# A change to a kernel

A Trainium2 kernel in Tile. Each change is traced through the code before it is run; then its result is given, and at the end why.

## The inputs

From the reference program:

~~~python
D_MODEL = 1024
BATCH = 1
SEQ = 512
DEPTH = 1
GRID_W = 64
CTX_LEN = 256
EPS = 1e-6
MIX_WIDTH = D_MODEL
MLA_HEADS = 8
MLA_NOPE = 64
MLA_ROPE = 32
MLA_V = 64
MLA_Q_RANK = 256
MLA_KV_RANK = 128
MLA_WIDTH = MLA_HEADS * MLA_V
LRU_WIDTH = MIX_WIDTH - MLA_WIDTH
LRU_BLOCKS = 8
LRU_BLOCK = LRU_WIDTH // LRU_BLOCKS
CONV_W = 4
CONV_LEFT = 2
RG_C = 8.0
ROPE_BASE = 10000.0
ROPE_AXIS = MLA_ROPE // 2
ATTN_SCALE = (MLA_NOPE + MLA_ROPE) ** -0.5
Q_BLOCK = 128
COL_Q = 0
COL_KV = COL_Q + MLA_Q_RANK
COL_KR = COL_KV + MLA_KV_RANK
COL_LRU_X = COL_KR + MLA_ROPE
COL_LRU_G = COL_LRU_X + LRU_WIDTH
IN_COLS = COL_LRU_G + LRU_WIDTH
N_EXPERTS = 64
TOP_K = 8
N_GROUPS = 8
TOPK_GROUPS = 4
EXPERT_FF = 256
SHARED_FF = 256
ROUTED_SCALE = 2.5
DISPATCH_BLOCK = 256
kernel_name = "hymba_mla_rglru_moe_dit_layer"
~~~

The reference program's inputs, by name, type and shape:

~~~text
x: float32 [1, 512, 1024]
c: float32 [1, 1024]
ctx: float32 [1, 256, 1024]
c_ctx: float32 [1024]
w_mod: float32 [1, 1024, 6144]
b_mod: float32 [1, 6144]
norm_mix_g: float32 [1, 1024]
w_in: float32 [1, 1024, 1440]
q_norm_g: float32 [1, 256]
w_q_up: float32 [1, 256, 768]
kv_norm_g: float32 [1, 128]
w_kv_up: float32 [1, 128, 1024]
conv_w: float32 [1, 4, 512]
conv_b: float32 [1, 512]
lru_w_a: float32 [1, 2, 8, 64, 64]
lru_b_a: float32 [1, 2, 512]
lru_w_x: float32 [1, 2, 8, 64, 64]
lru_b_x: float32 [1, 2, 512]
lru_lambda: float32 [1, 2, 512]
w_out: float32 [1, 1024, 1024]
norm_ffn_g: float32 [1, 1024]
router_w: float32 [1, 1024, 64]
router_bias: float32 [1, 64]
exp_w_gate: float32 [1, 64, 1024, 256]
exp_w_up: float32 [1, 64, 1024, 256]
exp_w_down: float32 [1, 64, 256, 1024]
sh_w_gate: float32 [1, 1024, 256]
sh_w_up: float32 [1, 1024, 256]
sh_w_down: float32 [1, 256, 1024]
final_norm_g: float32 [1024]
~~~

## The kernel

This version passes the check below. Parts that the changes do not touch are left out, as marked.

~~~python
from contextlib import ExitStack
import concourse.bass as bass
import concourse.tile as tile
from concourse import mybir
from concourse.bass import ds
from concourse.masks import make_identity
F32 = mybir.dt.float32
F32R = mybir.dt.float32r
BF = mybir.dt.bfloat16
I32 = mybir.dt.int32
AF = mybir.ActivationFunctionType
OP = mybir.AluOpType
AX = mybir.AxisListType
PSUM = bass.MemoryType.PSUM
DRAM = bass.MemoryType.DRAM
P = 128
D = 1024
KT = D // P
S = 512
SC = 256
ST = S + SC
NT = S // P
NTA = ST // P
H = 8
NOPE = 64
ROPE = 32
DQK = NOPE + ROPE
QR = 256
KVR = 128
C_KV = QR
C_KR = QR + KVR
C_LX = C_KR + ROPE
LW = 512
C_LG = C_LX + LW
LT = LW // P
E = 64
TOPK = 8
FF = 256
EPS = 1e-6
SCALE = DQK ** -0.5
ROUTED_SCALE = 2.5
CONV_W = 4
GC = (2.0 / 3.141592653589793) ** 0.5
XP = 2 + S + 1 + 2 + SC + 1
UL = XP - 3
UC0 = S + 3
NF = 3
CAPS = ([(128, 128), (128, 64, 32), (128, 64), (128, 32), (128, 29), (128, 20), (128, 13), (128,), (128,), (123,),
         (118,), (113,), (108,), (105,), (64, 32), (64, 32), (64, 31), (64, 29), (64, 27), (64, 26), (64, 24), (64, 23),
         (64, 21), (64, 20), (64, 18), (64, 16), (64, 14), (64, 12), (64, 10), (64, 9)]
        + [(n,) for n in (64, 64, 64, 64, 64, 63, 62, 60, 59, 58, 56, 55, 54, 52, 51, 49, 48, 47, 46, 44, 43, 41, 39,
                          32, 32, 32, 32, 32, 30, 27, 24)] + [(128,)] * NF)
CAPS = [sum(32 if n <= 32 else 64 if n <= 64 else 128 for n in c) for c in CAPS]
NOV = 96
PRI = {
    "fout": 630, "frs": 500, "fsq": 290, "gates_ew": -152, "gates_pe": 133, "lgp": -2, "mod1": 1926,
    "norm1": -105, "norm2": 270, "prep_k": 1088, "prep_q": 812, "qproj": -26, "rope": -235,
    "scan": -1327, "sgu": -27, "small_params": -378, "smul": -125, "split_q": -98, "stage_at": 165,
    "stage_down": 809, "stage_gather": 80, "stage_sel": -470, "stage_trans": 58, "upd": 60, "vproj": 590
}
ENG = {
    "aT": "A", "asq": "D", "fx0": "D", "fx1": "D", "fx2": "P", "fx3": "P", "g0.h": "A", "g0.l": "P",
    "g1.h": "A", "g1.l": "D", "g2.h": "D", "g2.l": "P", "g3.h": "P", "g3.l": "P", "gw.h": "P",
    "gw.l": "P", "h2": "D", "h2T": "A", "hm": "P", "ht0": "D", "ht1": "A", "kr0.h": "P", "kr0.l": "P",
    "kr1.h": "D", "kr1.l": "P", "krh": "A", "krl": "D", "kvn.h": "A", "kvn.l": "D", "l0.h": "A",
    "l0.l": "D", "l1.h": "D", "l1.l": "P", "l2.h": "D", "l2.l": "P", "l3.h": "P", "l3.l": "P",
    "lg1": "P", "lg2": "D", "pk": "A", "pt0": "A", "pt1": "A", "qf": "A", "qn.h": "D", "qn.l": "P",
    "qr": "P", "qr0": "D", "rs": "D", "sT": "A", "sb": "D", "sgT": "A", "sq.h": "A", "sq.l": "D",
    "tb": "D", "u.h": "D", "u.l": "D", "vs": "A", "wk.h": "A", "wk.l": "D", "wkv.h": "P", "wkv.l": "P",
# ... lines 70 to 80 stand in the diff
FAR = 4096
def rope_tables():
    import numpy as np
    n = np.arange(S)
    pos = np.stack([n // 64, n % 64], axis=0).astype(np.float32)
    inv = (np.float32(10000.0) ** (-np.arange(0, 16, 2, dtype=np.float32) / np.float32(16))).astype(np.float32)
    t = np.zeros((64, S), np.float32)
    for a in range(2):
        for half in range(2):
            for j in range(8):
                ang = pos[a] * inv[j]
                r = a * 16 + half * 8 + j
                t[r] = np.cos(ang)
                t[32 + r] = np.sin(ang) * (1.0 if half else -1.0)
    return t
def tile_kernel(tc, x, c, ctx, c_ctx, w_mod, b_mod, norm_mix_g, w_in, q_norm_g, w_q_up, kv_norm_g, w_kv_up,
                conv_w, conv_b, lru_w_a, lru_b_a, lru_w_x, lru_b_x, lru_lambda, w_out, norm_ffn_g,
                router_w, router_bias, exp_w_gate, exp_w_up, exp_w_down, sh_w_gate, sh_w_up, sh_w_down,
                final_norm_g, rope_t, out, caps=None, dbg=None):
    nc = tc.nc
    caps = CAPS if caps is None else caps
    dbg = dbg or {}
    root = ExitStack()
    root.enter_context(tc.manual_schedule(engines={mybir.EngineType.SP}))
    PE, ACT, DVE, POOL, SP = nc.tensor, nc.scalar, nc.vector, nc.gpsimd, nc.sync
    cst = root.enter_context(tc.tile_pool(name="cst", bufs=1))
    dram = root.enter_context(tc.tile_pool(name="dram", bufs=1, space=DRAM))
    h2d = dram.tile([S, D], F32, name="h2d")
    acc = dram.tile([S + P, D], F32, name="acc")
    yd = dram.tile([S * TOPK, D], F32, name="yd")
    def pick(name, default):
        return {"A": ACT, "D": DVE, "P": POOL}[ENG.get(name, default)]
    def cp(name, default, dst, src):
        e = pick(name, default)
        (e.copy if e is ACT else e.tensor_copy)(dst, src)
    def after(ins, other, reason):
        tc.add_manual_dep(ins, other.name, mybir.DependencyInfo(mybir.DependencyClass.Sync, mybir.DependencyReason.DATA),
                          reason=reason)
    def prio(name):
        def deco(f):
            def g(*args, **kw):
                off = PRI.get(name, 0)
                if not off:
                    return f(*args, **kw)
                with tc.high_priority(offset=off):
                    return f(*args, **kw)
            return g
        return deco
    def dump(name, sb, view=None):
        if name in dbg:
            SP.dma_start(dbg[name] if view is None else view(dbg[name]), sb)
    ident = cst.tile([P, P], F32, name="ident")
    make_identity(nc, ident)
    ones = cst.tile([P, P], F32, name="ones")
    DVE.memset(ones, 1.0)
    def rsqrt(pool, dst, src, n, name):
        t = pool.tile([P, n], I32, name=name + "i", bufs=1)
        DVE.tensor_scalar(t, src.bitcast(I32), 1, None, op0=OP.logical_shift_right)
        t2 = pool.tile([P, n], I32, name=name + "j", bufs=1)
        DVE.tensor_scalar(t2, t, -1.0, float(0x5F3759DF), op0=OP.mult, op1=OP.add)
        y = t2.bitcast(F32)
        a = pool.tile([P, n], F32, name=name + "a", bufs=1)
        b = pool.tile([P, n], F32, name=name + "b", bufs=1)
        for it in range(3):
            DVE.tensor_tensor(a, y, y, op=OP.mult)
            DVE.scalar_tensor_tensor(b, a, -0.5, src, op0=OP.mult, op1=OP.mult)
            o = dst
            DVE.scalar_tensor_tensor(o, b, 1.5, y, op0=OP.add, op1=OP.mult)
            y = o
    st_K, st_B, st_A, st_H, st_L, st_P = (ExitStack() for _ in range(6))
    cs2 = st_K.enter_context(tc.tile_pool(name="cs2", bufs=1))
    tab = cs2.tile([P, S], F32, name="tab")
    prow = tab[:, 0:P]
    pcol = cs2.tile([P, 64], F32, name="pcol")
    POOL.memset(prow[0:64], 0.0)
    r0 = 0
    col = {}
    for nm, src, n in (("gmix", norm_mix_g[0].rearrange("(k p) -> k p", p=P), 8),
                       ("qg", q_norm_g[0].rearrange("(k p) -> k p", p=P), 2),
                       ("kvg", kv_norm_g[0].rearrange("(k p) -> k p", p=P), 1),
# ... lines 161 to 184 left out
    DVE.tensor_scalar(cth, cth, 0.5, 0.5, op0=OP.mult, op1=OP.add)
# ... lines 186 to 191 left out
    ps = st_P.enter_context(tc.tile_pool(name="psm", bufs=1, space=PSUM))
    pK = st_K.enter_context(tc.tile_pool(name="pK", bufs=1))
# ... lines 194 to 198 left out
    pB = st_B.enter_context(tc.tile_pool(name="pB", bufs=1))
    pA = st_A.enter_context(tc.tile_pool(name="pA", bufs=1))
    hH = pA.tile([P, KT, ST], F32R, name="hH")
    hL = pA.tile([P, KT, ST], F32R, name="hL")
    pH = st_H.enter_context(tc.tile_pool(name="pH", bufs=1))
# ... lines 204 to 211 left out
    def split(hi, lo, src, name):
        cp(name + ".h", "A", hi, src)
        pick(name + ".l", "D").tensor_tensor(lo, src, hi.bitcast(F32), op=OP.subtract)
# ... lines 215 to 305 left out
    def mm3(p, wt, k, first, last, lat=True, cx=True):
        hv, lv = wt
        for i, (w, m) in enumerate(((hv, hH), (hv, hL), (lv, hH))):
            st, sp = first and i == 0, last and i == 2
# ... lines 310 to 366 left out
    pZ = st_Z.enter_context(tc.tile_pool(name="pZ", bufs=1, side="right"))
    pL = st_L.enter_context(tc.tile_pool(name="pL", bufs=1, side="right"))
# ... lines 369 to 418 left out
    def small_params():
# ... lines 420 to 423 left out
        DVE.tensor_scalar(sm[0], sm[1], 2.0, None, op0=OP.add)
        DVE.reciprocal(sm[2], sm[0])
        DVE.tensor_tensor(sm[0], sm[1], sm[2], op=OP.mult)
        DVE.tensor_tensor(sm[1], sm[0], sm[0], op=OP.mult)
# ... lines 428 to 430 left out
        DVE.scalar_tensor_tensor(sm[2], sm[2], 1.0, sm[0], op0=OP.add, op1=OP.mult)
        DVE.tensor_scalar(sm[3], lam, -1.0, 0.0, op0=OP.mult, op1=OP.max)
        DVE.scalar_tensor_tensor(sm[3], sm[2], 2.0, sm[3], op0=OP.mult, op1=OP.add)
        DVE.tensor_scalar(spp, sm[3], 4.0, None, op0=OP.mult)
# ... lines 435 to 446 left out
    A, B, W = {}, {}, {}
# ... lines 448 to 472 left out
    def gates_ew(i, d, zs):
# ... lines 474 to 483 left out
        DVE.scalar_tensor_tensor(tx, tx, 1.0, us[i], op0=OP.add, op1=OP.mult)
        DVE.scalar_tensor_tensor(w, w, 1.0, ta, op0=OP.add, op1=OP.mult)
        A[i, d], W[i, d], B[i, d] = a, w, tx
# ... lines 487 to 490 left out
    def scan(i, d):
        a, b = A[i, d], B[i, d]
# ... lines 493 to 534 left out
    wg = wtile(C4, 0, "g0")
# ... lines 536 to 559 left out
        DVE.scalar_tensor_tensor(x_, h_, 1.0, x_, op0=OP.add, op1=OP.mult)
# ... lines 561 to 628 left out
    pT = st_T.enter_context(tc.tile_pool(name="pT", bufs=1))
# ... lines 630 to 638 left out
    def vproj(t):
# ... lines 640 to 642 left out
        cp("vs", "A", vsb[:, t].rearrange("p h d -> p (h d)"), p[:, 0:512])
    @prio("prep_kr")
    def prep_kr(i):
        for hh in range(2):
            cp("krh", "A", kHt[i][64:96, hh, :], krF[64:96, :])
            pick("krl", "D").tensor_tensor(kLt[i][64:96, hh, :], krF[64:96, :], kHt[i][64:96, hh, :].bitcast(F32), op=OP.subtract)
    @prio("prep_k")
    def prep_k(i, cx, p):
# ... lines 651 to 654 left out
        for hh in range(2):
            pv_ = p[64 * hh:64 * hh + 64, 0:c1 - c0]
            cp("pk", "A", kh[0:64, hh, c0:c1], pv_)
            DVE.tensor_tensor(kl[0:64, hh, c0:c1], pv_, kh[0:64, hh, c0:c1].bitcast(F32), op=OP.subtract)
    @prio("prep_q")
    def prep_q(i, hh, p, qf, rt, eng):
# ... lines 661 to 664 left out
        cp("qf", "A", qf, p)
        eng.tensor_tensor(rt[64:96, :], qf[64:96, :], tab[64:96, :], op=OP.mult)
        eng.tensor_tensor(qf[64:96, :], qf[96:128, :], tab[96:128, :], op=OP.mult)
        eng.tensor_tensor(qf[64:96, :], qf[64:96, :], rt[64:96, :], op=OP.add)
# ... lines 669 to 702 left out
    ps = st_P.enter_context(tc.tile_pool(name="psa", bufs=1, space=PSUM))
    pT2 = st_T2.enter_context(tc.tile_pool(name="pT2", bufs=1))
# ... lines 705 to 725 left out
        pm = pT2.tile([P, ST], F32, tag="P", name="P", bufs=2)
# ... lines 727 to 729 left out
    def scale(u):
        DVE.reciprocal(SM[u][:, 1:2], SM[u][:, 1:2])
        DVE.tensor_scalar(Pm[u], Pm[u], SM[u][:, 1:2], None, op0=OP.mult)
    @prio("trans")
    def trans(u):
        pt = pT2.tile([P, NTA, P], F32, tag="PT", name="PT", bufs=3)
        for hf in range(2):
# ... lines 737 to 741 left out
            cp(f"pt{hf}", "A", o, p[:, 0:3 * P])
# ... lines 743 to 761 left out
    for n, u in enumerate(units):
# ... lines 763 to 773 left out
        elif n == LT:
# ... lines 775 to 778 left out
            pW0 = root.enter_context(tc.tile_pool(name="pW0", bufs=1, side="right"))
            yH = pW0.tile([P, KT, S], F32R, tag="g0", name="yH")
# ... lines 781 to 801 left out
    pW1 = root.enter_context(tc.tile_pool(name="pW1", bufs=1, side="right"))
# ... lines 803 to 816 left out
    ps = st_X.enter_context(tc.tile_pool(name="pso", bufs=1, space=PSUM))
# ... lines 818 to 823 left out
    pW2 = root.enter_context(tc.tile_pool(name="pW2", bufs=1, side="right"))
    pR = root.enter_context(tc.tile_pool(name="pR", bufs=1))
    pE = root.enter_context(tc.tile_pool(name="pE", bufs=1))
    pO = st_O.enter_context(tc.tile_pool(name="pO", bufs=1))
# ... lines 828 to 830 left out
        return pE.tile([P, n], F32, tag=tag, name=name, bufs=b)
# ... lines 832 to 857 left out
    g2b = pR.tile([P, D], F32, name="g2b")
    brd(g2b, 6)
    jj = pR.tile([P, 8, 8], F32, name="jj")
    POOL.iota(jj, pattern=[[-1, 8], [1, 8]], base=0, channel_multiplier=0, allow_small_or_imprecise_dtypes=True)
    POOL.tensor_scalar(jj, jj, 0.0, None, op0=OP.is_lt)
    jj32 = pR.tile([P, NT, 8, 8], F32, name="jj32")
    POOL.tensor_copy(jj32, jj[:, None].to_broadcast([P, NT, 8, 8]))
    onb = pR.tile([P, P], BF, name="onb")
    POOL.memset(onb, 1.0)
    ltri = pR.tile([P, P], BF, name="ltri")
    POOL.memset(ltri, 1.0)
    POOL.affine_select(out=ltri, in_=ltri, pattern=[[1, P]], compare_op=OP.is_gt, fill=0.0, base=0, channel_multiplier=-1)
    ir = pR.tile([P, P], F32, name="ir")
    POOL.iota(ir, pattern=[[1, P]], base=0, channel_multiplier=0, allow_small_or_imprecise_dtypes=True)
    ic = pR.tile([P, 1], F32, name="ic")
    POOL.iota(ic, pattern=[[0, 1]], base=0, channel_multiplier=1, allow_small_or_imprecise_dtypes=True)
    isf = pR.tile([P, E], F32, name="isf")
    POOL.tensor_scalar(isf, ir[:, 0:E], float(NF), None, op0=OP.is_ge)
    spad = pR.tile([P, 1], F32, name="spad")
    POOL.tensor_scalar(spad, ic, float(S), None, op0=OP.add)
    icf = pR.tile([P, 1], F32, name="icf")
    POOL.tensor_scalar(icf, ic, float(NF), None, op0=OP.is_ge)
    posR = pR.tile([P, NT, E], F32, name="posR")
    V = pR.tile([P, NT, E, 7], BF, name="V")
# ... lines 882 to 909 left out
    DVE.scalar_tensor_tensor(A2, A2, 1.0, gfb, op0=OP.add, op1=OP.mult)
# ... lines 911 to 930 left out
    def tr2(t):
# ... lines 932 to 934 left out
        cp("h2T", "A", h2T[:, :, t * P:(t + 1) * P], p.rearrange("p (k t) -> p k t", k=KT))
# ... lines 936 to 959 left out
    order = ORDER
    GS, DS, NW = (5, 0, 1, 4, 2, 3), (0, 1, 2, 3, 4, 5), 6
# ... lines 962 to 978 left out
    blocks, at = [], 0
    for n, r in enumerate(order):
        if n >= E - LATE:
            assert caps[r] <= P
            at = 0
        for u in range(0, caps[r], 32):
            if at % P == 0:
                b = Blk()
                b.q, b.units, b.dyn, b.late = len(blocks), [], None, False
                blocks.append(b)
            blocks[-1].units.append((n, r, u))
            at += 32
    for b in blocks:
        ns = [u[0] for u in b.units]
        w = 128 if len(set(ns)) == 1 else 64 if len(ns) == 4 and ns[0] == ns[1] and ns[2] == ns[3] else 32
        b.tiles = [(c, min(w, 32 * len(ns) - c)) + b.units[c // 32] for c in range(0, 32 * len(ns), w)]
# ... lines 995 to 1001 left out
    for b in blocks[-LATE:]:
        b.late = True
    loads, seen, last = [], set(), {}
    for b in blocks:
# ... lines 1006 to 1008 left out
        for u in b.units:
            last[u[0]] = b.q
    loads = loads[:2 * NW] + sorted(loads[2 * NW:], key=lambda z: (z[2], z[1] == "d"))
    XS = NX - NW
# ... lines 1013 to 1025 left out
    def load_upto(m):
        while loads:
            n, what, _ = loads[0]
            r = order[n]
            if n > m or r < E - NF and "routed" not in state or n >= NW and last[prev[n]] > state[what]:
                return
            loads.pop(0)
            if n not in eid:
                eid[n] = r - (E - NF) if r >= E - NF else SP.value_load(eids[0:1, r:r + 1], min_val=0, max_val=E - 1)
# ... lines 1035 to 1051 left out
    st_M = ExitStack()
    st_M.enter_context(tc.manual_schedule(engines={mybir.EngineType.PE}))
# ... lines 1054 to 1062 left out
    DVE.tensor_scalar(scr, scr, 0.5, 0.5, op0=OP.mult, op1=OP.add)
# ... lines 1064 to 1071 left out
    DVE.tensor_reduce(m1, selg, axis=AX.X, op=OP.max)
    DVE.tensor_tensor(eq, selg, m1[:, :, None].to_broadcast(G), op=OP.is_equal)
    DVE.scalar_tensor_tensor(se, eq, -1e30, selg, op0=OP.mult, op1=OP.add)
    DVE.tensor_reduce(m2, se, axis=AX.X, op=OP.max)
    DVE.tensor_reduce(cn, eq, axis=AX.X, op=OP.add)
    DVE.tensor_scalar(cn, cn, 1.5, -1e30, op0=OP.is_lt, op1=OP.mult)
    DVE.tensor_tensor(cn, cn, m1, op=OP.add)
    DVE.tensor_tensor(m2, m2, cn, op=OP.max)
    DVE.tensor_tensor(m1, m1, m2, op=OP.add)
# ... lines 1081 to 1086 left out
    DVE.tensor_tensor(gt, gi, go, op=OP.is_gt)
    DVE.tensor_tensor(ge, gi, go, op=OP.is_equal)
    DVE.tensor_tensor(ge, ge, jj32, op=OP.mult)
    DVE.tensor_tensor(gt, gt, ge, op=OP.add)
    DVE.tensor_reduce(cn, eq, axis=AX.X, op=OP.add)
# ... lines 1092 to 1096 left out
        DVE.max(out=m8[:, t, :], in_=sel[:, t, :])
        DVE.match_replace(out=rep[:, t, :], in_to_replace=m8[:, t, :], in_values=sel[:, t, :], imm_value=-3e38)
    ch = pO.tile(T4, BF, name="ch")
    DVE.tensor_tensor(ch, sel, rep, op=OP.not_equal)
# ... lines 1101 to 1107 left out
    key = pO.tile([P, E], F32, name="key")
    kc = pR.tile([P, 4], F32, name="kc")
    DVE.tensor_scalar(key[0:E], pcn[0:E, 0:E], 64.0, 64.0, op0=OP.mult, op1=OP.add)
    DVE.tensor_copy(kc[0:E, 1:2], pcn[0:E, E:E + 1])
    DVE.tensor_tensor(key[0:E], key[0:E], isf[0:E], op=OP.mult)
    DVE.tensor_scalar(kc[0:E, 0:1], kc[0:E, 1:2], 64.0, 64.0, op0=OP.mult, op1=OP.add)
    DVE.tensor_tensor(key[0:E], key[0:E], ir[0:E, 0:E], op=OP.subtract)
    DVE.scalar_tensor_tensor(kc[0:E, 0:1], kc[0:E, 0:1], icf[0:E], ic[0:E], op0=OP.mult, op1=OP.subtract)
    DVE.tensor_scalar(key[0:E], key[0:E], kc[0:E, 0:1], None, op0=OP.is_gt)
    DVE.tensor_reduce(kc[0:E, 2:3], key[0:E], axis=AX.X, op=OP.add)
    perm = pR.tile([P, E], F32, name="perm")
# ... lines 1119 to 1121 left out
    eids = pR.tile([1, E], I32, name="eids")
    DVE.tensor_copy(eids, pe_[0:1, 0:E])
    dump("eids", eids)
    state["routed"] = True
    load_upto(NF)
    ws = se.rearrange("p (t g) j -> p t (g j)", t=NT)
    wsum = pO.tile([P, NT], F32, name="wsum")
    DVE.tensor_tensor(ws, ch, scr, op=OP.mult)
    DVE.tensor_reduce(wsum, ws, axis=AX.X, op=OP.add)
    DVE.reciprocal(wsum, wsum)
    DVE.tensor_scalar(wsum, wsum, ROUTED_SCALE, None, op0=OP.mult)
    DVE.tensor_tensor(ws, ws, wsum[:, :, None].to_broadcast(T4), op=OP.mult)
    ppos = pn("ppos")
    for t in range(NT):
        for t2 in range(t + 1):
            PE.matmul(ppos[:, t * E:(t + 1) * E], ltri if t2 == t else onb, ch[:, t2, :], start=(t2 == 0), stop=(t2 == t))
    pm1 = eq.rearrange("p (t g) j -> p t (g j)", t=NT)
    DVE.scalar_tensor_tensor(pm1.rearrange("p t e -> p (t e)"), ppos[:, 0:NT * E], 1.0,
                             ch.rearrange("p t e -> p (t e)"), op0=OP.add, op1=OP.mult)
    sgu(2, 4, 6)
    sTs = []
    for src in (pm1, ws):
        p = pn("ptr")
        for t in range(NT):
            PE.transpose(p[0:E, t * P:(t + 1) * P], src[:, t, :], ident)
        sTs.append(et("sv", "sT"))
        cp("sT", "A", sTs[-1][0:E, :], p[0:E, :])
    sgu(2, 6, 8)
    def ranked(sT):
        p = pn("ppr")
        for t in range(NT):
            PE.matmul(p[:, t * E:(t + 1) * E], sT[0:E, t * P:(t + 1) * P], perm[0:E], start=True, stop=True)
        return p[:, 0:NT * E].rearrange("p (t e) -> p t e", t=NT)
    def tables(pw_):
        DVE.tensor_scalar(rep, posR, 0.5, None, op0=OP.is_ge)
        cnt = et("sv", "cnt")[:, 0:NT * E]
        for t in range(NT):
            DVE.tensor_tensor_scan(cnt[:, t * E:(t + 1) * E], ones[:, 0:E], rep[:, t, :], 0.0, op0=OP.mult, op1=OP.add)
        DVE.tensor_scalar(V[:, :, :, 3], cnt.rearrange("p (t e) -> p t e", t=NT), -1.0, None, op0=OP.add)
        DVE.tensor_copy(V[:, :, :, 4], pw_)
        DVE.tensor_tensor(rep, pw_, V[:, :, :, 4], op=OP.subtract)
        DVE.tensor_copy(V[:, :, :, 5], rep)
        DVE.tensor_tensor(rep, rep, V[:, :, :, 5], op=OP.subtract)
        DVE.tensor_copy(V[:, :, :, 6], rep)
    pse = None
    @prio("stage_sel")
    def stage_sel(b):
        b.sv = sv = pE.tile([P, NT, P], BF, tag="svb", name="sv", bufs=2)
        if b.rows < P:
            DVE.memset(sv, 0.0)
        for c, w, n, r, u in b.runs:
            col_ = posR[:, :, r] if b.dyn is None else b.dyn[0]
            DVE.tensor_tensor(sv[:, :, c:c + w], iot[:, u:u + w][:, None, :].to_broadcast([P, NT, w]),
                              col_[:, :, None].to_broadcast([P, NT, w]), op=OP.is_equal)
    yw = []
    @prio("stage_gather")
    def stage_gather(b, p=None, c0=0, c1=7):
        if p is None:
            p = pse.tile([P, 512], F32, tag="ix", name="ix", bufs=1)
        for c, w, n, r, u in b.tiles:
            for t in range(NT):
                v = V[:, t, r, c0:c1] if b.dyn is None else b.dyn[1][:, t, :]
                PE.matmul(p[c:c + w, c0:c1], b.sv[:, t, c:c + w], v, start=(t == 0), stop=(t == NT - 1))
        m = b.rows
        if c0 == 0:
            b.tk = tk = pE.tile([P, 1], F32, tag="t1", name="t1", bufs=4)
            b.ix = pE.tile([P, 1], I32, tag="bix", name="bix", bufs=8)
            DVE.tensor_reduce(tk[0:m], p[0:m, 0:3], axis=AX.X, op=OP.add)
            DVE.tensor_scalar(b.ix[0:m], tk[0:m], float(FAR), None, op0=OP.add)
            b.hg = et("hg", "hg")
            POOL.indirect_dma_start(out=b.hg[0:m], out_offset=None, in_=h2d,
                                    in_offset=bass.IndirectOffsetOnAxis(ap=b.ix[0:m, :1], axis=0),
                                    bounds_check=S - 1, oob_is_err=False)
        if c1 == 7:
            b.w = pE.tile([P, 1], F32, tag="bw", name="bw", bufs=8)
            b.iy = pE.tile([P, 1], I32, tag="biy", name="biy", bufs=8)
            if b.late:
                DVE.tensor_scalar(b.iy[0:m], b.tk[0:m], float(FAR), spad[0:m], op0=OP.add, op1=OP.min)
            else:
                t2 = pE.tile([P, 1], F32, tag="t2", name="t2", bufs=2)
                DVE.scalar_tensor_tensor(t2[0:m], b.tk[0:m], float(TOPK), p[0:m, 3:4], op0=OP.mult, op1=OP.add)
# ... lines 1203 to 1209 stand in the diff
    pw_ = ranked(sTs[1])
    ixp = [pn("ix0")]
    stage_gather(blocks[0], ixp[0], 0, 3)
    stage_sel(blocks[1])
    sgu(3, 1, 3)
    smul(2)
    ixp.append(pn("ix1"))
    stage_gather(blocks[1], ixp[1], 0, 3)
    sgu(3, 3, 8)
    tables(pw_)
    smul(3)
    st_O.close()
    st_E2 = ExitStack()
# ... lines 1223 to 1237 stand in the diff
        for i0 in range(0, KT, 4):
            p = pse.tile([P, 512], F32, tag="tr", name="tr", bufs=2)
# ... lines 1240 to 1246 stand in the diff
    def stage_gu(b):
        m = b.rows
        p = pse.tile([P, 512], F32, tag="gu", name="gu", bufs=2)
        for k in range(KT):
            for c, w, n, r, u in b.tiles:
                PE.matmul(p[c:c + w, :], b.hT[:, k, c:c + w], wg[n][:, :, k, :], start=(k == 0), stop=(k == KT - 1))
        b.act = et("act", "act")
        ACT.activation(b.act[0:m], p[0:m, 0:FF], AF.Silu)
        DVE.tensor_tensor(b.act[0:m], b.act[0:m], p[0:m, FF:2 * FF], op=OP.mult)
    @prio("stage_at")
    def stage_at(b):
        m = b.rows
        p = pse.tile([P, 512], F32, tag="at", name="at", bufs=1)
        b.aT = et("aT", "aT")[:, 0:2 * m].rearrange("p (k c) -> p k c", k=2)
        for k in range(2):
            PE.transpose(p[:, k * m:(k + 1) * m], b.act[0:m].rearrange("t (p k) -> t k p", k=2)[:, k, :], ident[0:m, 0:m])
        cp("aT", "A", b.aT, p[:, 0:2 * m].rearrange("p (k c) -> p k c", k=2))
    @prio("stage_down")
    def stage_down(b):
        m = b.rows
        p = pse.tile([P, 1024], F32, tag="dn", name="dn", bufs=1)
        for n0 in range(0, D, 512):
            for k in range(2):
                for c, w, n, r, u in b.tiles:
                    PE.matmul(p[c:c + w, n0:n0 + 512], b.aT[:, k, c:c + w], wd_[n][:, k, n0:n0 + 512],
                              start=(k == 0), stop=(k == 1))
        y = et("y", "y")
        DVE.scalar_tensor_tensor(y[0:m], p[0:m], b.w[0:m], g2b[0:m], op0=OP.mult, op1=OP.mult)
        if b.dyn is not None:
            return y
        if b.late:
            POOL.indirect_dma_start(out=acc, out_offset=bass.IndirectOffsetOnAxis(ap=b.iy[0:m, :1], axis=0),
                                    in_=y[0:m], in_offset=None, bounds_check=S + P - 1, oob_is_err=True, compute_op=OP.add)
            return
        ins = POOL.indirect_dma_start(out=yd, out_offset=bass.IndirectOffsetOnAxis(ap=b.iy[0:m, :1], axis=0),
                                      in_=y[0:m], in_offset=None, bounds_check=S * TOPK - 1, oob_is_err=False).ins
        if yw:
            tc.declare_no_dep(ins, group="yd", reason="every token and choice has a row of its own")
        tc.add_to_no_dep_group("yd", ins)
        yw.append(ins)
    def over_table():
        ccol = pR.tile([P, 8], F32, name="ccol")
        tot = caps
        DVE.memset(ccol, 0.0)
        DVE.tensor_scalar(ccol[0:E, 0:1], ic[0:E], 0.0, float(tot[0]), op0=OP.mult, op1=OP.add)
        for r in range(1, E):
            if tot[r] != tot[r - 1]:
                DVE.tensor_scalar(ccol[0:E, 1:2], ic[0:E], float(r), float(tot[r] - tot[r - 1]), op0=OP.is_ge, op1=OP.mult)
                DVE.tensor_tensor(ccol[0:E, 0:1], ccol[0:E, 0:1], ccol[0:E, 1:2], op=OP.add)
        yield
        pov = pse.tile([P, 512], F32, tag="ix", name="pov", bufs=1)
        PE.matmul(pov[0:E, 0:1], perm[0:E], kc[0:E, 1:2], start=True, stop=True)
        DVE.tensor_tensor(ccol[0:E, 1:2], pov[0:E, 0:1], ccol[0:E, 0:1], op=OP.subtract)
        nb = ccol[0:E, 2:3]
        for j in range(4):
            DVE.tensor_scalar(ccol[0:E, 3:4], ccol[0:E, 1:2], float(j * P), None, op0=OP.is_gt)
            DVE.tensor_tensor(nb, nb, ccol[0:E, 3:4], op=OP.add)
        utri = pR.tile([P, E], F32, name="utri")
        DVE.tensor_scalar(utri[0:E], ir[0:E, 0:E], ic[0:E], None, op0=OP.is_ge)
        yield
        pcu = pse.tile([P, 512], F32, tag="ix", name="pcu", bufs=1)
        PE.matmul(pcu[0:E, 0:1], utri[0:E], nb, start=True, stop=True)
        PE.matmul(pcu[0:1, 1:2], ones[0:E, 0:1], nb, start=True, stop=True)
        cum = ccol[0:E, 4:5]
        DVE.tensor_copy(cum, pcu[0:E, 0:1])
        nov = pR.tile([1, 1], I32, name="nov")
        DVE.tensor_copy(nov, pcu[0:1, 1:2])
        DVE.tensor_tensor(ccol[0:E, 5:6], cum, nb, op=OP.subtract)
        DVE.scalar_tensor_tensor(ccol[0:E, 6:7], ccol[0:E, 5:6], -float(P), ccol[0:E, 0:1], op0=OP.mult, op1=OP.add)
        gA = pR.tile([P, NOV], F32, name="gA")
        gB = pR.tile([P, NOV], F32, name="gB")
        DVE.tensor_scalar(gA[0:E], ir[0:E, 0:NOV], cum, None, op0=OP.is_ge)
        DVE.tensor_scalar(gB[0:E], ir[0:E, 0:NOV], ccol[0:E, 5:6], None, op0=OP.is_ge)
        DVE.tensor_tensor(gB[0:E], gB[0:E], gA[0:E], op=OP.subtract)
        yield
        pot = pse.tile([P, 512], F32, tag="ix", name="pot", bufs=1)
        PE.matmul(pot[0:1, 0:NOV], ones[0:E, 0:1], gA[0:E], start=True, stop=True)
        PE.matmul(pot[:, P:P + NOV], ccol[0:E, 6:7].to_broadcast([E, P]), gB[0:E], start=True, stop=True)
        ovr = pR.tile([1, NOV], I32, name="ovr")
        DVE.tensor_scalar(ovr, pot[0:1, 0:NOV], float(E - 1), None, op0=OP.min)
        obase = pR.tile([P, NOV], F32, name="obase")
        DVE.scalar_tensor_tensor(obase, ir[:, 0:NOV], float(P), pot[:, P:P + NOV], op0=OP.mult, op1=OP.add)
        yield nov, ovr, obase
    NB = len(blocks)
# ... lines 1331 to 1337 stand in the diff
            (t, k), (w, n) = rest.pop(0)
            if w in "sd":
                z = dtile(n, [P, 2, D], "yl")
            else:
                if w == "g":
                    place[n] = gtile(n, [P, 4, D], "yl")
                z = place[n][:, 0:2, :] if w == "g" else place[n][:, 2:4, :]
            ins = SP.dma_start(z, ydv[t, :, k:k + 2, :]).ins
            for y_ in yw:
                after(ins, y_, "rows of all blocks but the last")
            yl[t, k] = z
    def add_pair(t, k):
        x_ = xs[:, t]
        for j in range(2):
            DVE.tensor_tensor(x_, x_, yl[t, k][:, j, :], op=OP.add)
    def shared_load():
        w = dtile(XS, [P, 2, D], "wd_s")
        SP.dma_start(w.rearrange("p k f -> p (k f)"), sh_w_down[0].rearrange("(p k) f -> p (k f)", k=2))
        return w
    def shared_scale():
        for k in range(2):
            DVE.tensor_tensor(wd_s[:, k, :], wd_s[:, k, :], g2b, op=OP.mult)
    def shared_down(t):
        pt = pse.tile([P, 512], F32, tag="at", name="at", bufs=1)
        sT = et("aT", "sgT").rearrange("p (k t) -> p k t", k=2)
        for k in range(2):
            PE.transpose(pt[:, k * P:(k + 1) * P], sga[t].rearrange("t (p k) -> t k p", k=2)[:, k, :], ident)
        cp("sgT", "A", sT, pt[:, 0:FF].rearrange("p (k t) -> p k t", k=2))
        for n0 in range(0, D, 512):
            p = pse.tile([P, 512], F32, tag="gu", name="sd", bufs=2)
# ... lines 1368 to 1378 stand in the diff
        sga[t] = sgk[:, t]
    table = over_table()
    for i, b in enumerate(blocks):
        if i + 1 < NB:
            stage_gu(blocks[i + 1])
        stage_at(b)
        if i + 2 < NB:
            stage_trans(blocks[i + 2])
        if i == 0:
            stage_gather(blocks[LA - 1])
            stage_sel(blocks[LA])
        if i + LA < NB:
            stage_gather(blocks[i + LA])
        if i + LA + 1 < NB:
            stage_sel(blocks[i + LA + 1])
        stage_down(b)
        state["g"], state["d"] = min(i + 1, NB - 1), i
        load_upto(E - 1)
        j = i - last[XS]
        if j == 0:
            xs = gtile(XS, [P, NT, D], "xs")
            wd_s = shared_load()
        elif j == 3:
            shared_scale()
        elif 4 <= j < 4 + NT:
            shared_down(j - 4)
        if i >= NB - LATE - 1:
            assert not loads and j >= 3 + NT, (i, j, loads, last[XS])
            sum_loads(i)
        if i == NB - 2:
            add_pair(0, 0)
            add_pair(0, 2)
# ... lines 1411 to 1417 stand in the diff
    DVE.memset(rz[:, 0:1], 0.0)
    ACT.activation(rz[:, 1:2], rz[:, 0:1], AF.Sqrt)
    ya = [et("hg", "ya") for _ in range(NT)]
    fgb = et("hT", "fgb")
    SP.dma_start(fgb, final_norm_g[None, :].to_broadcast([P, D]))
    for t in range(NT):
        SP.dma_start(ya[t], acc[t * P:(t + 1) * P, :])
    fs = [None]
    p = pse.tile([P, D], F32, tag="dn", name="fs", bufs=1)
    fs.append([p[:, 0:512], p[:, 512:1024]])
    for t in range(2, NT):
        fs.append([pse.tile([P, 512], F32, tag=("tr", "gu")[t % 2], name="fs", bufs=2) for _ in range(2)])
    for t in range(1, NT):
        for k in range(4):
            for h in range(2):
                PE.matmul(fs[t][h], ident, yl[t, k - k % 2][:, k % 2, h * 512:(h + 1) * 512], start=(k == 0), stop=(k == 3))
    add_pair(0, 4)
    add_pair(0, 6)
    for t in range(1, NT):
        add_pair(t, 4)
        add_pair(t, 6)
        for h in range(2):
            x_ = xs[:, t, h * 512:(h + 1) * 512]
            DVE.tensor_tensor(x_, x_, fs[t][h], op=OP.add)
# ... lines 1442 to 1466 stand in the diff
        rs_ = SP.value_load(ovr[0:1, ds(iv, 1)], min_val=0, max_val=E - 1)
        es_ = SP.value_load(eids[0:1, ds(rs_, 1)], min_val=0, max_val=E - 1)
        b = Blk()
        b.rows, b.q, b.tiles, b.runs, b.late = P, 0, [(0, P, -1, 0, 0)], [(0, P, -1, 0, 0)], True
        wdma.clear()
        wg[-1], wd_[-1] = load_gu(es_, E - 1), load_d(es_, E - 1)
        rv = DVE.value_load(ovr[0:1, ds(iv, 1)], min_val=0, max_val=E - 1)
        oc = pE.tile([P, NT], F32, name="oc")
        ov = pE.tile([P, NT, 7], BF, name="ov")
        DVE.tensor_copy(oc, posR[:, :, ds(rv, 1)].rearrange("p t o -> p (t o)"))
        DVE.tensor_copy(ov, V[:, :, ds(rv, 1), :].rearrange("p t o c -> p t (o c)"))
        ob = pE.tile([P, 1], F32, name="ob")
        DVE.tensor_copy(ob, obase[:, ds(iv, 1)])
        DVE.tensor_scalar(oc, oc, ob, None, op0=OP.subtract)
        b.dyn = (oc, ov)
        stage_sel(b)
        stage_gather(b)
        stage_trans(b)
        stage_gu(b)
        stage_at(b)
        y = stage_down(b)
        idb = pE.tile([P, 256], F32, tag="act", name="idb", bufs=2).bitcast(BF)[:, 0:P]
        DVE.tensor_copy(idb, ident)
        for t in range(NT):
            p = pse.tile([P, 512], F32, tag="at", name="pos", bufs=1)
            PE.matmul(p[:, 0:P], b.sv[:, t, :], idb, start=True, stop=True)
            so = et("aT", "so")[:, 0:P]
            DVE.tensor_copy(so, p[:, 0:P])
            for h in range(2):
                z = pse.tile([P, 512], F32, tag="gu", name="pov2", bufs=2)
                x_ = xs[:, t, h * 512:(h + 1) * 512]
# ... lines 1498 to 1504 stand in the diff
_INS = ['x', 'c', 'ctx', 'c_ctx', 'w_mod', 'b_mod', 'norm_mix_g', 'w_in', 'q_norm_g', 'w_q_up', 'kv_norm_g', 'w_kv_up',
        'conv_w', 'conv_b', 'lru_w_a', 'lru_b_a', 'lru_w_x', 'lru_b_x', 'lru_lambda', 'w_out', 'norm_ffn_g',
        'router_w', 'router_bias', 'exp_w_gate', 'exp_w_up', 'exp_w_down', 'sh_w_gate', 'sh_w_up', 'sh_w_down',
        'final_norm_g']
_OUTS = [((1, S, D), 'float32')]
def kernel(**inputs):
    import numpy as _np
    import concourse.bacc as _bacc
    import concourse.tile as _tile
    from concourse import mybir as _mybir
    from concourse.bass_utils import run_bass_kernel_spmd as _run
    nc = _bacc.Bacc("TRN2", target_bir_lowering=False, num_devices=1)
    arrays, args = {}, []
    for name in _INS + ['rope_t']:
        a = rope_tables() if name == 'rope_t' else _np.ascontiguousarray(inputs[name])
        arrays[f"in_{name}_dram"] = a
        args.append(nc.dram_tensor(f"in_{name}_dram", a.shape, _mybir.dt.from_np(a.dtype), kind="ExternalInput").ap())
    for i, (shape, dtype) in enumerate(_OUTS):
        dt = _mybir.dt.from_np(_np.dtype(dtype))
        args.append(nc.dram_tensor(f"out_{i}_dram", shape, dt, kind="ExternalOutput").ap())
    with _tile.TileContext(nc) as tc:
        tile_kernel(tc, *args)
    r = _run(nc, [arrays], core_ids=[0])
    got = tuple(r.results[0][f"out_{i}_dram"] for i in range(len(_OUTS)))
    return got[0]
~~~

## The check

Each version is built for the chip and then run in the instruction-level simulator with its race detector on. The run must end, and the outputs must be finite and agree with the reference within bounds. A version can fail by a data race, a semaphore race, a deadlock, NaN or inf, wrong values, a read of memory that it has not written, or a refusal by the build. The simulator fills memory that was never written with NaN and refuses most reads of bytes that still belong to an earlier tile. Tile gives a tile its slot at its first write; tiles of one tag take their slots in the order in which the code first writes them, while other ready work may be reordered; a deadlock over slots is found when the kernel is built.

## Change 1, to the kernel above

~~~diff
--- before.py
+++ after.py
@@ -70,11 +70,11 @@
     "wo.h": "A", "wo.l": "D", "wq.h": "A", "wq.l": "D", "wqu.h": "D", "wqu.l": "D", "x1": "D",
     "yat.h": "D", "ylr.h": "A", "ylr.l": "P"
 }
-ORDER = [61, 62, 63, 35, 60, 48, 52, 21, 43, 38, 9, 50, 34, 2, 46, 28,
-         53, 29, 47, 59, 27, 22, 41, 36, 16, 24, 39, 40, 1, 25, 4, 19,
-         20, 26, 15, 5, 58, 31, 49, 30, 3, 51, 6, 18, 17, 42, 23, 37,
-         45, 32, 8, 44, 55, 0, 57, 54, 56, 33, 14, 7, 12, 10, 11, 13]
-LATE = 5
+ORDER = [61, 62, 63, 49, 43, 20, 60, 13, 11, 47, 52, 41, 22, 33, 4, 21,
+         24, 38, 55, 8, 37, 42, 6, 51, 31, 30, 54, 53, 5, 23, 26, 39,
+         56, 2, 15, 1, 18, 14, 36, 29, 3, 25, 34, 45, 0, 17, 7, 50,
+         40, 27, 59, 12, 28, 16, 44, 46, 58, 57, 35, 48, 32, 9, 19, 10]
+LATE = 3
 OUTST = 3
 NX = 52
 L0 = 2
@@ -1203,7 +1203,7 @@
                 DVE.tensor_scalar(b.iy[0:m], t2[0:m], float(FAR * TOPK), None, op0=OP.add)
             DVE.tensor_reduce(b.w[0:m], p[0:m, 4:7], axis=AX.X, op=OP.add)
     LA = 4
-    st_M.enter_context(tc.manual_schedule(engines={mybir.EngineType.DVE}))
+    st_M.enter_context(tc.manual_schedule(engines={mybir.EngineType.DVE, mybir.EngineType.Activation}))
     DVE.tensor_copy(posR, ranked(sTs[0]))
     stage_sel(blocks[0])
     sgu(3, 0, 1)
@@ -1223,15 +1223,13 @@
     pE2 = st_E2.enter_context(tc.tile_pool(name="pE2", bufs=1))
     load_upto(NW - 2)
     sgk = pE2.tile([P, NT, FF], F32, name="sgk")
-    for i in range(2):
-        stage_gather(blocks[i], ixp[i], 3, 7)
     st_X.close()
     st_E = ExitStack()
     pse = st_E.enter_context(tc.tile_pool(name="pse", bufs=1, space=PSUM))
     for tag, n, bufs in (("dn", 1024, 1), ("ix", 512, 1), ("at", 512, 1), ("gu", 512, 2), ("tr", 512, 2)):
         pse.tile([P, n], F32, tag=tag, name=tag, bufs=bufs)
     @prio("stage_trans")
-    def stage_trans(b):
+    def stage_trans(b, eng="D"):
         m = b.rows
         flat = et("hT", "hT")
         b.hT = flat[:, 0:KT * m].rearrange("p (k c) -> p k c", c=m)
@@ -1240,7 +1238,7 @@
             for i in range(4):
                 PE.transpose(p[:, i * m:(i + 1) * m], b.hg[0:m, (i0 + i) * P:(i0 + i + 1) * P], ident[0:m, 0:m])
             if i0:
-                cp("ht1", "D", flat[:, i0 * m:(i0 + 4) * m], p[:, :4 * m])
+                cp("ht1", eng, flat[:, i0 * m:(i0 + 4) * m], p[:, :4 * m])
             else:
                 cp("ht0", "A", flat[:, i0 * m:(i0 + 4) * m], p[:, :4 * m])
     @prio("stage_gu")
@@ -1331,7 +1329,7 @@
     load_upto(NW - 1)
     ydv = yd.rearrange("(t p k) f -> t p k f", p=P, k=TOPK)
     pairs = [(t, k) for t in range(NT) for k in range(0, TOPK, 2)]
-    homes = [("s", XS)] + [(w, n) for n in range(E - 5, E) for w in "dgh"]
+    homes = [("s", XS)] + sorted([(w, n) for n in range(E - 5, E) for w in "dgh"], key=lambda z: (last[z[1]], z[1]))
     yl, rest, place = {}, list(zip(pairs, homes)), {}
     def sum_loads(i):
         while rest and (rest[0][1][0] == "s" or last[rest[0][1][1]] <= i):
@@ -1368,11 +1366,13 @@
             for k in range(2):
                 PE.matmul(p, sT[:, k, :], wd_s[:, k, n0:n0 + 512], start=(k == 0), stop=(k == 1))
             ACT.copy(xs[:, t, n0:n0 + 512], p)
-    stage_trans(blocks[0])
+    stage_trans(blocks[0], "A")
+    stage_trans(blocks[1], "A")
     stage_sel(blocks[2])
     stage_gu(blocks[0])
-    stage_trans(blocks[1])
     stage_gather(blocks[2])
+    for i in range(2):
+        stage_gather(blocks[i], None, 3, 7)
     stage_sel(blocks[3])
     for t in range(NT):
         ACT.copy(sgk[:, t], sga[t])
@@ -1411,7 +1411,6 @@
         if i in (10, 12, 14, 16):
             got = next(table)
             nov, ovr, obase = got or (None,) * 3
-    st_M.enter_context(tc.manual_schedule(engines={mybir.EngineType.Activation}))
     sf = pR.tile([P, NT], F32, name="sf")
     rf = pR.tile([P, NT], F32, name="rf")
     rz = pR.tile([P, 2], F32, name="rz")
@@ -1442,25 +1441,33 @@
     xo = gtile(E - 5, [P, NT, D], "xo")
     def fsq(t):
         ACT.activation(et("y", "jk"), xs[:, t], AF.Square, accum_out=sf[:, t:t + 1])
-    def fout(t):
-        s_, r_ = sf[:, t:t + 1], rf[:, t:t + 1]
+    def frs(t):
+        s_, r_ = sf[:, t:t + 2], rf[:, t:t + 2]
+        y = pR.tile([P, 2, 2], F32, tag=f"fr{t}", name="fr", bufs=1)
         DVE.tensor_scalar(s_, s_, 1.0 / D, EPS, op0=OP.mult, op1=OP.add)
         if t == 0:
-            DVE.tensor_tensor(s_, s_, rz[:, 1:2], op=OP.max)
-        y = pR.tile([P, 2], F32, tag=f"fr{t}", name="fr", bufs=1)
+            DVE.tensor_scalar(s_, s_, rz[:, 1:2], None, op0=OP.max)
         ACT.activation(r_, s_, AF.Sqrt)
-        DVE.reciprocal(y[:, 0:1], r_)
-        DVE.tensor_tensor(y[:, 1:2], y[:, 0:1], y[:, 0:1], op=OP.mult)
-        DVE.scalar_tensor_tensor(y[:, 1:2], y[:, 1:2], -0.5, s_, op0=OP.mult, op1=OP.mult)
-        DVE.scalar_tensor_tensor(r_, y[:, 1:2], 1.5, y[:, 0:1], op0=OP.add, op1=OP.mult)
-        DVE.scalar_tensor_tensor(xo[:, t], xs[:, t], r_, fgb, op0=OP.mult, op1=OP.mult)
+        DVE.reciprocal(y[:, 0], r_)
+        DVE.tensor_tensor(y[:, 1], y[:, 0], y[:, 0], op=OP.mult)
+        DVE.scalar_tensor_tensor(y[:, 1], y[:, 1], -0.5, s_, op0=OP.mult, op1=OP.mult)
+        DVE.scalar_tensor_tensor(r_, y[:, 1], 1.5, y[:, 0], op0=OP.add, op1=OP.mult)
+    def fout(t):
+        DVE.scalar_tensor_tensor(xo[:, t], xs[:, t], rf[:, t:t + 1], fgb, op0=OP.mult, op1=OP.mult)
         SP.dma_start(out[0, t * P:(t + 1) * P, :], xo[:, t])
-    for t in range(NT):
+    def fadd(t):
         DVE.tensor_tensor(xs[:, t], xs[:, t], ya[t], op=OP.add)
         fsq(t)
-        if t:
-            fout(t - 1)
-    fout(NT - 1)
+    fadd(0)
+    fadd(1)
+    fadd(2)
+    frs(0)
+    fadd(3)
+    fout(0)
+    fout(1)
+    frs(2)
+    fout(2)
+    fout(3)
     st_M.close()
     n_ov = nc.values_load(nov[0:1, 0:1], min_val=0, max_val=NOV)
     with tc.For_i(0, n_ov, 1) as iv:
@@ -1498,7 +1505,10 @@
                 PE.matmul(z, so, y[:, h * 512:(h + 1) * 512], start=True, stop=True)
                 DVE.tensor_tensor(x_, x_, z, op=OP.add)
             fsq(t)
-            fout(t)
+            if t % 2:
+                frs(t - 1)
+                fout(t - 1)
+                fout(t)
     st_E.close()
     st_E2.close()
     root.close()
~~~

### Trace

1. The hunks in order.
   - `ORDER` is a new list and `LATE` goes from 5 to 3. This touches block packing, `last`, and the choice between `acc` and `yd`.
   - `st_M` takes Activation into manual order together with DVE. The later line that entered Activation is removed.
   - The early `stage_gather(blocks[i], ixp[i], 3, 7)` for i = 0, 1 is removed. It used PSUM from the pool closed by `st_X`.
   - `stage_trans` gains `eng`.
   - `homes` is sorted by `(last, n)`.
   - The prologue now runs trans(0), trans(1), sel(2), gu(0), gather(2), gather(0, 3..7), gather(1, 3..7), sel(3). It touches tags `hT`, `svb`, `ix` and `tr`.
   - The tail is split into `fadd`, `frs` and `fout`, touching `sf`, `rf` and `fr{t}`. The overflow loop follows it.

2. Packing. `CAPS` in units of 32 is 8, 7, 6, 5, 5, 5, 5 for ranks 0 to 6, then 4 for 7 to 13, 3 for 14 to 29, 2 for 30 to 52, 1 for 53 to 60 and 4 for 61 to 63. The total is 183. The new list names each rank from 0 to 63 once.
   - The late ranks are 9, 19 and 10, with 4 + 3 + 4 = 11 units, so 172 units come before them. That is 43 full blocks, and `NB` = 46.
   - `at = 0` starts blocks 43, 44 and 45 at n = 61, 62 and 63, so `blocks[-LATE:]` are exactly those. `assert caps[r] <= P` holds for 128, 96 and 128.
   - Block 44 has 96 rows and one expert, so its tile is (0, 96), and `if b.rows < P` clears `sv`.

3. Does `assert not loads and j >= 3 + NT` hold? `XS` = 52 − 6 = 46. Units through n = 46 come to 142, so its last unit is 141 and `last[46]` = 35. The first test is at i = NB − LATE − 1 = 42, where j = 7, which meets 3 + 4 exactly. `shared_down(3)` runs at j = 7, ahead of `sum_loads(42)` in the same trip, so `wd_s` is finished with in program order.
   - For `loads`, at i = 42 the state is g = 43 and d = 42. The slot map and `prev` are in lines left out. Experts up to n = 58 end by unit 167, block 41, so any predecessor among them passes.

4. Sorted `homes`. `last` for n = 59 to 63 is 42, 42, 43, 44, 45, so the sort changes nothing, and g still precedes h for each n. At i = 42 seven homes open, then three in each of the trips 43, 44 and 45, which makes 16. `add_pair(0, 0)` and `add_pair(0, 2)` at i = 44 find `yl` filled at i = 42. Every block that writes `yd` has i ≤ 42, and `stage_down(b)` precedes `sum_loads(i)`, so `yw` is complete when `after(ins, y_, ...)` walks it.

5. Late rows: is any row of `acc` out of range? `b.iy` is the minimum of the token and `spad`, which is at most S + 127, and `acc` has S + P rows. The three accumulating DMAs have no no-dep declaration. The Trainium skill's DMA page warns that an accumulate beside another access to the same bytes loses data without a semaphore wait; here Tile orders accesses to the one tile `acc`. Its initial fill is in lines left out.

6. `eng`: `cp("ht1", eng, ...)` goes through `ENG.get(name, default)`, and `ENG` has `"ht1": "A"`. The argument is therefore ignored, and `ht0` stays on DVE. Reading PSUM is legal for both engines by the skill's PSUM page.

7. Two transposes before the first `stage_gu`: two `hT` tiles are now live at once, where formerly `stage_gu(blocks[0])` came between them. The buffer count of `et("hT", ...)` is in lines left out, so this cannot be decided here.

8. The moved gathers read `b.sv`. How many `sv` tiles must live together? The allocation is `b.sv = sv = pE.tile([P, NT, P], BF, tag="svb", name="sv", bufs=2)`, so there are two slots.
   - First trips: `stage_sel(blocks[0])` writes sv0 into one slot and `stage_sel(blocks[1])` writes sv1 into the other. `stage_gather(blocks[0], ixp[0], 0, 3)` and its twin for block 1 read them for columns 0 to 2.
   - Formerly the columns 3 to 6 were gathered before `st_X.close()`, so both tiles had their last readers ahead of `stage_sel(blocks[2])`.
   - Now `stage_sel(blocks[2])` comes first. Its first write, a DVE `tensor_tensor` with `op=OP.is_equal` or the `memset`, needs a third `svb` slot. Only a release of sv0 or sv1 can give one.

9. Who releases sv0? A tile is released when all its accessors are done. The last accessor of sv0 is the PE matmul `PE.matmul(p[c:c + w, c0:c1], b.sv[:, t, c:c + w], v, ...)` inside `stage_gather(blocks[0], None, 3, 7)`. That call now stands after `stage_gather(blocks[2])`.
   - PE is under `manual_schedule`, so it keeps code order: the matmuls of gather(2) come before those of gather(0, 3..7).
   - The matmuls of gather(2) read sv2, which DVE writes in `stage_sel(blocks[2])`.
   - That write waits for sv0's slot, which waits for gather(0, 3..7) on PE.
   - The cycle is DVE sel(2) → release of sv0 → PE gather(0) → PE gather(2) → DVE sel(2). sv1 gives no way out, since its last reader, gather(1, 3..7), stands later still.

10. Could another order break the cycle? Tiles of one tag are first written in code order, so sv2 cannot be skipped. PE may not move gather(0) ahead of gather(2), and DVE is manual as well. `prio` does not alter a manual engine's order. `bufs=2` is printed on the tile call itself, so no hidden table changes it. The cycle stands on every schedule.

11. Remaining places. `ix` with `bufs=1` is filled by gather(2), then gather(0), then gather(1), each evacuated by DVE reads placed directly after it, so it adds no cycle of its own. `t1` has four slots and three `tk` tiles live, which fits. In the moved gathers c0 = 3, so `p[0:m, 3:4]` and `p[0:m, 4:7]` are exactly the columns written.

12. Tail. `frs(0)` follows `fadd(2)`, so `sf[:, 0:2]` is written by both `accum_out`s. `rz[:, 1:2]` is a legal [P, 1] scalar, and `y[:, 0]` is [P, 2], matching `r_`. `frs(2)` follows `fadd(3)`, and each `fout` follows its `frs`. In the overflow loop t = 1 and t = 3 trigger `frs(t - 1)` after both sums exist. No fault appears here.

13. Weighing. The `svb` cycle is certain and met while slots are being assigned, before any value is computed. The `hT` count is only a possible second fault, of the same kind. The forecast is a deadlock over the two `svb` slots, expected to be found when the kernel is built.

Verdict before the run: it deadlocks (chance of passing: 4 in 100).

### Result

The version deadlocked.

~~~text
DeadlockException: Deadlock detected!
Tile sv_3840 (needed by I-3841, InstTensorTensor from kernel.py::1174) is waiting for a slot of tag 'svb' of pool 'pE' (bufs=2); all of that tag's slots are held by sv_3713, sv_3735.
Tile wgu_4022 (needed by I-4023, InstDMACopy from kernel.py::964) is waiting for a slot of tag 'g0' of pool 'pW0' (bufs=1); all of that tag's slots are held by wgu_3483.
If the tiles on a line above must be live at the same time, raise bufs= for their tag or give some of them another tag.
  line 1535, in kernel: with _tile.TileContext(nc) as tc:
~~~

## Trying a fix

Steps 8 to 10 found this: `sv_3840` is the tile of `stage_sel(blocks[2])`, and `sv_3713` and `sv_3735` are those of blocks 0 and 1. Their last readers must precede that selection. The `wgu_4022` line is likely the stalled queue's consequence.

~~~diff
--- before.py
+++ after.py
@@ -1369,9 +1369,9 @@
     stage_trans(blocks[0], "A")
     stage_trans(blocks[1], "A")
+    for i in range(2):
+        stage_gather(blocks[i], None, 3, 7)
     stage_sel(blocks[2])
     stage_gu(blocks[0])
     stage_gather(blocks[2])
-    for i in range(2):
-        stage_gather(blocks[i], None, 3, 7)
     stage_sel(blocks[3])
     for t in range(NT):
~~~

Both old `svb` tiles now meet their last PE reads before `stage_sel(blocks[2])` and the matmuls of gather(2), so two slots suffice. `ix` is still filled and evacuated one tile at a time, and `tables(pw_)` comes earlier. The new `ORDER`, three late blocks and manual Activation order have not yet run, so a fault hidden behind the deadlock remains possible, though the trace found none. Chance of passing: 82 in 100.

The patched version passed the check.

The run confirms that the deadlock is gone and that no hidden fault followed; the patched version was not run on a chip. The patch cures the fault and keeps both early transposes and the late 3..7 gathers. It gives up only placing those gathers behind `stage_sel(blocks[2])`, `stage_gu(blocks[0])` and `stage_gather(blocks[2])`. The try's "must precede that selection" is stricter than the rule: if the two gathers stood after `stage_sel(blocks[2])` but before `stage_gather(blocks[2])`, PE could still reach the reader that frees the slot. That order was not run. The reading of `wgu_4022` was a guess at left-out lines; the pass shows only that this wait did not remain.

## Why change 1 failed

The deciding rule is that a tile's slot is free only after its last accessor, and that a manually ordered engine cannot step past a blocked instruction to reach that accessor. The printed `bufs=2` and the `manual_schedule` call for PE supply the facts; the cycle of step 9 does not need the manual order of DVE. Before the change, the 3..7 gathers stood before `st_X.close()`, ahead of `stage_sel(blocks[2])`, so two slots sufficed.

On a chip. The build stops while the instructions are being ordered, so no program exists and nothing reaches a chip.

The trace in hindsight. Steps 8 and 9 decided it, the first with the slot count and the second with the cycle; both hold. The packing was recounted as 183 units, 172 before the late ranks, 46 blocks, and `last[46]` = 35.

Step 7 was left open on unprinted lines. The patched version keeps both `stage_trans` calls ahead of `stage_gu(blocks[0])`, so this order of the `hT` tiles is accepted; the pass does not show their buffer count. Step 3 rested partly on the unseen `prev`, and step 5 on the unseen fill of `acc`; the patched version keeps both and passes. Step 10's "`prio` does not alter a manual engine's order" was assumed, not printed. The trace did not foresee the `g0` line.

To carry over. When a change moves a tile's last reader later on manually ordered engines, count the tiles of that tag still awaiting a reader at each new first write and compare with `bufs`. If the new tile needs one more slot, check whether the reader that would free it stands behind an instruction that reads the new tile, or behind one that waits through another engine on the new tile's first write.
